# A change to a kernel

A Trainium2 kernel in raw Bass. Each change is traced through the code before it is run; then its result is given, and at the end why.

## The inputs

From the reference program:

~~~python
D_MODEL = 1024
BATCH = 1
SEQ = 256
DEPTH = 2
CTX_LEN = 256
GRID_W = 64
N_MIXERS = 4
Q_BLOCK = 128
ROPE_THETA = 10000.0
NORM_EPS = 1e-6
N_MOD = 9
D_FF = 2816
NEG_INF = -1e30
DA_QK_DIM = 64
DA_HEADS = D_MODEL // (2 * DA_QK_DIM)
DA_V_DIM = 2 * DA_QK_DIM
DA_QKV = 2 * DA_HEADS * 2 * DA_QK_DIM + DA_HEADS * DA_V_DIM
GA_HEAD_DIM = 128
GA_HEADS = D_MODEL // GA_HEAD_DIM
GA_KV_HEADS = 2
MLA_HEADS = 16
MLA_Q_RANK = 256
MLA_KV_RANK = 128
MLA_NOPE_DIM = 64
MLA_ROPE_DIM = 32
MLA_V_DIM = 64
SWA_HEAD_DIM = 64
SWA_HEADS = D_MODEL // SWA_HEAD_DIM
SWA_KV_HEADS = 2
WINDOW = 128
BAND = Q_BLOCK + 2 * WINDOW
DEPTH_2 = 1
HEAD_DIM = 64
DSA_GROUPS = ((128, 1), (512, 4), (2048, 16))
DSA_HEADS_PER_GROUP = 4
DSA_HEADS = DSA_HEADS_PER_GROUP * len(DSA_GROUPS)
MOBA_HEADS = 8
MOBA_BLOCK = 256
MOBA_TOPK = 3
MOBA_Q_CHUNK = 64
D_FF_2 = ((8 * D_MODEL // 3 + 127) // 128) * 128
DSA_WIDTH = DSA_HEADS * HEAD_DIM
MOBA_WIDTH = MOBA_HEADS * HEAD_DIM
EPS = 1e-6
NEG = -1e30
def setup_inputs(seed=0):
    out = dict(first_inputs(seed))
    for name, value in second_inputs(seed + 1).items():
        if name != "x":
            out[name + "_2"] = value
    return out
def setup_inputs(seed=0):
    import zlib
    import numpy as np
    out = dict(_drawn_inputs(seed))
    spreads = {}
    factors = {'da_subln': 4.321,
     'ga_q_norm': 8.0,
     'ga_k_norm': 8.0,
     'norm_ffn1_2': 8.0,
     'norm_mix_2': 8.0,
     'norm_ffn2_2': 23.447,
     'norm_final_2': 8.123}
    for name, (base, spread) in spreads.items():
        noise = np.random.default_rng([zlib.crc32(name.encode()), seed]).standard_normal(out[name].shape)
        drawn = base * np.exp(spread * noise) if base else spread * noise
        out[name] = __import__('jax').numpy.asarray(drawn.astype(out[name].dtype))
    for name, factor in factors.items():
        out[name] = (out[name] * factor).astype(out[name].dtype)
    return out
~~~

## The kernel

This version passes the check below. Parts that the changes do not touch are left out, as marked.

~~~python
import numpy as np
import concourse.bass as bass
import concourse.mybir as mybir
D = 1024
CH = D // 128
CTX, SEQ = 256, 256
TOK = CTX + SEQ
FULL, LAT = slice(0, TOK), slice(CTX, TOK)
DFF = 2816
FCH = DFF // 128
EPS = 1e-6
MASKED = -1e30
GRID_W = 64
THETA = 10000.0
RING = 6
AHEAD = 4
TW = 1024
DA_HEADS, DA_QK = 8, 64
GA_HEADS, GA_KV, GA_DIM = 8, 2, 128
# ... lines 20 to 28 left out
COL = {}
# ... lines 30 to 32 left out
    COL[_name] = _at
    _at += _n
NCOL = _at
# ... lines 36 to 39 left out
def halves(tok):
    return [LAT, slice(0, CTX)] if tok == FULL else [LAT]
def sub_blocks():
# ... lines 43 to 52 left out
    body_tiles = {"ffn": 2 * FCH, "da": 3 * DA_HEADS, "ga": 2 * GA_KV + GA_HEADS, "b2": 30 + 3 * CH}
    out, t, f, norms, sums, gated, pieces = [], 0, 0, 0, 0, 0, 0
    for n, (kind, tok_in, tok_out, layer, part) in enumerate(spec):
# ... lines 56 to 65 left out
        t = b["t_out"] + b["out_tiles"]
# ... lines 67 to 69 left out
    for b in out:
        if b["kind"] == "ffn":
            cols[b["t_out"]:b["t_out"] + 3 * CH] = [128 * (k1 - k0) for k0, k1 in out_parts("ffn")] * CH
        elif b["kind"] == "b2":
            cols[b["t_body"] + 32:b["t_out"]:3] = [6 * 128] * CH
# ... lines 75 to 89 stand in the diff
        nonlocal t, idx
        it = {"what": what, "s": s, "g": g, "tok": tok, "t": t, "idx": idx, "norm": False, "rope": False, **more}
        t, idx = t + 1, idx + 1
        return it
    if kind == "da":
# ... lines 95 to 113 stand in the diff
            ng = 3 if s < 2 else 1
            items = [item(w, s, g, LAT, par=s % 2) for g in range(ng) for w in "qkv"]
            sets.append({"s": s, "items": items, "q": items[0::3], "k": items[1::3], "v": items[2::3],
                         "units": [{"qt": qt, "j": j, "keys": 128 * (qt + 1), "ocol": (2 * j + qt) * 128}
                                   for j in (0, 1) for qt in (1, 0)]})
    for st in sets:
        st["first_unit"] = U
        for u in st["units"]:
# ... lines 122 to 127 stand in the diff
        nonlocal turns, ropes, norms, heads
        entry = [op, x, None]
        if op in ("ss", "rot", "vtr", "T", "oss"):
            entry[2] = turns
            turns += 1
        if op == "rot":
            ropes += 1
            x["rope_n"] = ropes
        if op == "ss":
            norms += 1
            x["norm_n"] = norms
        if op in ("ss", "vtr", "oss"):
            x["turn"] = entry[2]
        if op == "oss":
            heads += 1
        order.append(entry)
    def add_T(u):
        u["blocks"] = [(g, kt) for g in range(len(u["set"]["v"])) for kt in range(u["tiles"])]
# ... lines 146 to 154 left out
        it, _, k1 = part
# ... lines 156 to 159 left out
        op, it, _ = pending.pop(n)
# ... lines 161 to 164 left out
        for n, (_, _, due) in enumerate(pending):
# ... lines 166 to 168 left out
    def prepare_all(of):
        while True:
            n = next((n for n, (_, it, _) in enumerate(pending) if any(it is o for o in of)), None)
            if n is None:
                return
            prepare(n)
    def parts(s):
        if s >= len(sets):
# ... lines 177 to 187 stand in the diff
    if kind != "b2":
        lead += parts(ahead)[:CH // 2]
    for part in lead:
        begun.add(part[0]["idx"])
        add_part(part)
        prepare_due()
    units = [u for st in sets for u in st["units"]]
    if kind == "b2":
        filler = [(n, k, k + 2, 0) for n in range(2) for k in range(0, CH, 2)]
# ... lines 197 to 202 stand in the diff
        while count and len(filler) > kept and filler[0][3] <= done:
            add("early", filler.pop(0)[:3])
            clock += 1
            count -= 1
    LAG = 2
    for U in range(len(units) + LAG):
        done = heads
        u = units[U] if U < len(units) else None
        old = units[U - LAG] if U >= LAG else None
        mine = []
        if u:
# ... lines 214 to 220 stand in the diff
        if 1 <= U <= len(units):
            add("C", units[U - 1])
        for part in mine[:third]:
# ... lines 224 to 230 left out
        for part in mine[third:2 * third]:
            add_part(part)
        fill(fills)
        prepare_due()
        if old:
# ... lines 236 to 247 stand in the diff
            add_part(part)
            prepare_due()
        fill(fills)
# ... lines 251 to 253 left out
    prepare_all([it for _, it, _ in pending])
    kept = 0
    fill(len(filler))
    prepare_all([it for _, it, _ in pending])
    return order, idx, len(first)
def build(nc, A):
# ... lines 260 to 278 left out
    take, _ = region(H0)
    h = take("h", [CH, TOK])
    take, _ = region(U0)
    u_hi, u_lo = take("u_hi", [CH, TOK], F32R), take("u_lo", [CH, TOK], F32R)
    take, _ = region(U0)
    y = take("y", [CH, TOK])
    take, _ = region(U0)
    final = take("final", [CH, SEQ])
    take, _ = region(GU0)
    gu_hi, gu_lo = take("gu_hi", [FCH, TOK], F32R), take("gu_lo", [FCH, TOK], F32R)
    take, _ = region(GU0 + 4 * TOK * 4)
    first_a = take("first_a", [7, D])
    take, _ = region(GU0 + FCH * TOK * 4)
    first_b = take("first_b", [9, D])
    take, _ = region(U0)
    lam_t = take("lam_t", [2, DA_QK])
    take, _ = region(GU0 + (FCH - ADA_FREE) * TOK * 4)
    ada_hi = take("ada_hi", [2, D])
    take, _ = region(GU0 + (2 * FCH - ADA_FREE) * TOK * 4)
    ada_lo = take("ada_lo", [2, D])
    take, _ = region(U0 + CH * TOK * 4)
    ada_out = take("ada_out", [ADA_SLOTS, D])
    take, _ = region(GU0)
    v1 = take("v1", [4, TOK])
    take, at = region(GU0)
    q_st, k_st = take("q_st", [2, 768]), take("k_st", [2, 768])
# ... lines 305 to 311 left out
    o_hi, o_lo = take("o_hi", [CH, TOK], F32R), take("o_lo", [CH, TOK], F32R)
    o_raw, o_sq, rs = take("o_raw", [TOK]), take("o_sq", [TOK]), take("rs", [TOK])
    n_sq = take("n_sq", [2, TOK])
# ... lines 315 to 321 left out
    take, _ = region(MIX0 - (2 * SEQ + 2 * 768 + 2 * 768 + 2048) * 4)
    sig_a, sig_b, mg = take("sig_a", [2, SEQ]), take("sig_b", [2, SEQ]), take("mg", [2, SEQ])
    take, _ = region(RING0)
    w_raw, w_hi = take("w_raw", [RING, TW]), take("w_hi", [RING, TW], F32R)
    take, _ = region(RING0)
# ... lines 327 to 329 left out
    col = take("col", [NCOL])
    mcol = take("mcol", [2, 2 * MODS])
    a_col, g_col = take("a_col", [12, CH]), take("g_col", [12, CH])
    ones = take("ones", [128])
    rstd = take("rstd", [TOK])
    sqsum = rstd
    sq = take("sq", [2, TOK])
# ... lines 337 to 342 left out
    psum = nc.alloc_psum_tensor("psum", [128, 8, 512], F32)
    PVB, SUMS, RSTD = 2, 6, 7
    ITEM_BANKS = (2, 3, 4, 5)
    PAIR_BANKS = (2, 4, 0)
    TURN = (3, 7)
# ... lines 348 to 353 left out
    hi_ready, lo_ready, tile_used = sem("hi_ready"), sem("lo_ready"), sem("tile_used")
# ... lines 355 to 365 left out
    v1_ready, uhi_ready, ulo_ready = sem("v1_ready"), sem("uhi_ready"), sem("ulo_ready")
    silu_ready, g_ready, ghi_ready, gu_ready = sem("silu_ready"), sem("g_ready"), sem("ghi_ready"), sem("gu_ready")
    y_evac, ysq_ready, yacc_ready, yss_ready = sem("y_evac"), sem("ysq_ready"), sem("yacc_ready"), sem("yss_ready")
    sqsum_zero, ymul_ready = sem("sqsum_zero"), sem("ymul_ready")
    out_ready, out_done = sem("out_ready"), sem("out_done")
    MS = {}
    for kind in ("da", "ga", "b2"):
        MS[kind] = {name: sem(f"{kind}_{name}") for name in (
            "proj_evac", "turn_ready", "turn_free0", "turn_free1", "rs_ready", "normed", "qk_ready", "s_ready", "biased",
            "max_part", "max_ready", "exp_done", "recip", "comb_part", "pc_ready", "pv_ready", "osq_ready",
            "o_evac", "on_ready", "ohi_ready", "olo_ready")}
# ... lines 377 to 382 left out
        both = [(slice(0, CTX), 2 * b["layer"] + 1), (LAT, 2 * b["layer"])]
# ... lines 384 to 399 left out
    def sq_of(c, tok):
        return sq[:, c % 2, tok]
    def tail_of(b, half):
# ... lines 403 to 408 stand in the diff
            splits = [x for x in BLOCKS if x["split"] and x["n"] < b["n"]]
            return lat_done, sum(len(tail_of(x, LAT)) for x in splits) + tail_of(b, LAT).index(i) + 1
        parts = len(out_parts(b["kind"]))
        return tile_used, b["t_out"] + parts * (j + 1)
# ... lines 413 to 419 stand in the diff
    def item_bank(it, n_first):
        return ITEM_BANKS[it["idx"]] if it["idx"] < n_first else it["idx"] % 2
    plans = {b["kind"]: mixer_plan(b["kind"], b["t_body"]) for b in BLOCKS if b["kind"] != "ffn"}
# ... lines 423 to 428 stand in the diff
    def latents(it):
        n = width(it["tok"])
        off = it.get("place", it["g"]) * SEQ + n - SEQ
        return (q_st if it["what"] == "q" else k_st)[:, it["par"], off:off + SEQ]
    def v_tile(it, kt):
        off = it["g"] * SEQ + kt * 128
        return v_st[:, it["par"], off:off + 128]
    def scores_of(kind, u):
        b0 = 4 + 2 * (u["U"] % 2)
        if kind == "da":
# ... lines 439 to 445 stand in the diff
    def slope_col(kind, u, g):
        s = u["set"]["s"]
# ... lines 448 to 457 left out
    def _(sp):
        sp.dma_start(silu_t[:, :, :], A["cond_t"]).then_inc(cond_in, 16)
        sp.dma_start(silu_c[:, :, :], A["cond"]).then_inc(consts_in, 16)
        sp.dma_start(col[:, :], A["columns"]).then_inc(consts_in, 16)
# ... lines 462 to 466 left out
        def load(src, t):
            if t >= RING:
                sp.wait_ge(tile_used, t - RING + 1)
            sp.dma_start(w_raw[:, t % RING, 0:COLS[t]], src).then_inc(raw_landed[t % RING], 16)
# ... lines 471 to 479 left out
        for b in BLOCKS:
            t0 = b["t_body"]
            if b["kind"] == "ffn":
                first, body_steps, out_tiles = b["ada"]
# ... lines 484 to 499 left out
                        sp.wait_ge(tile_used, b["t_out"])
# ... lines 501 to 516 left out
        for half in range(2):
# ... lines 518 to 536 left out
    def _(act):
# ... lines 538 to 546 left out
        def heads_to(t):
            while made[0] <= min(t, N_TILES - 1):
                head(made[0])
                made[0] += 1
        def refill(t):
            heads_to(t + AHEAD)
        def rstd_of(out, ss, scale, ready, freed=None, log=None):
            log = out if log is None else log
            ln = scalar.activation(log, ss, ACT.Ln, bias=eps, scale=scale)
            if freed is not None:
                ln.then_inc(*freed[:1], 1)
                act.wait_ge(*freed)
            else:
                ln.then_inc(ln_done, 1)
                logs[0] += 1
                act.wait_ge(ln_done, logs[0])
            scalar.activation(out, log, ACT.Exp, scale=-0.5).then_inc(ready, 1)
# ... lines 564 to 611 left out
        def piece_square(b, i):
            _, tok, bank = b["pieces"][i]
# ... lines 614 to 651 left out
                refill(up)
            scalar.preload_act_table_set(EXP_SET)
        def output(b):
# ... lines 655 to 661 stand in the diff
                        if i == mine[-2 if b["kind"] == "ffn" else -4]:
                            heads_to(t_end - 1)
                        piece_square(b, i)
# ... lines 665 to 682 left out
        def mixer(b):
            kind = b["kind"]
            S = MS[kind]
            order, _, n_first = plans[kind]
            scale = {"da": DA_QK ** -0.5, "ga": GA_DIM ** -0.5, "b2": 1.0}[kind]
            normed, last_oss = 0, None
            ss_turn = {}
            def evacuate(x):
                tile_done(x["t"])
# ... lines 692 to 709 stand in the diff
                        evacuate(x[0])
                elif op == "ss":
                    act.wait_ge(S["turn_ready"], turn + 1)
# ... lines 713 to 716 left out
                elif op == "S":
# ... lines 718 to 722 left out
                    for m in range(2 if kind == "da" else 1):
                        if kind == "da":
                            src = scores_of(kind, x)[:, m, :]
                        else:
                            src = scores_of(kind, x) if kind == "ga" else sbias[:, U % 2, 0:n]
                        scalar.activation(prob[:, U % 2, m * 512:m * 512 + n], src, ACT.Exp,
                                          bias=stat[:, U % 4, 2 + m:3 + m], scale=scale,
                                          accum_out=stat[:, U % 4, 4 + m:5 + m]).then_inc(S["exp_done"], 1)
                elif op == "T":
                    u, a, e = x
# ... lines 733 to 746 stand in the diff
                        for j in range(2):
                            p = slice(64 * j, 64 * j + 64)
                            last = scalar.activation(y_hi[p, s, :], psum[p, PVB, 256 * j:256 * j + 256], ACT.Copy)
# ... lines 750 to 758 stand in the diff
            for j in range(CH):
                for n, sig in ((0, sig_a), (1, sig_b)):
                    tile_done(t0 + 3 * j + n)
# ... lines 762 to 777 left out
    def _(dve):
        vec = nc.vector
# ... lines 780 to 782 left out
        vec.memset(ones[:, :], 1.0).then_inc(set_up, 1)
# ... lines 784 to 851 left out
        def v_part(nb, p, tok, c, r=None):
# ... lines 853 to 873 left out
        def piece(b, i):
            j, tok, bank = b["pieces"][i]
# ... lines 876 to 939 left out
        def ffn_body(b):
            tok, f = b["tok"], b["f"]
            n0, first, _ = b["ada"]
            for m in range(FCH):
# ... lines 944 to 952 left out
                dve.wait_ge(tile_used, b["t_body"] + 2 * m + 2)
# ... lines 954 to 960 left out
        def output(b):
            n, tok = b["n"], b["tok_out"]
            if b["layer"] is None:
                nb = BLOCKS[n + 1] if n + 1 < len(BLOCKS) else END
                weight = 1.0 if b["part"] == 1 else 0.5
                for i, (j, _, bank) in enumerate(b["pieces"]):
                    dve.wait_ge(*piece_end(b, i))
                    vec.scalar_tensor_tensor(out=h[:, j, tok], in0=psum[:, bank, tok], scalar=weight,
                                             in1=h[:, j, tok], op0=ALU.mult, op1=ALU.add).then_inc(h_ready, 1)
                    if j:
                        hacc(nb, 0, LAT, j - 1)
                return
            vec.memset(sqsum[:, tok], 0.0).then_inc(sqsum_zero, 1)
# ... lines 974 to 980 stand in the diff
                        ada_tile_in(n1 + x, x % ADA_SLOTS)
                        ada(ada_tile("output", x % ADA_SLOTS), n1 + x, 0)
# ... lines 983 to 985 left out
        def mixer(b):
# ... lines 987 to 994 left out
            def combine(u):
# ... lines 996 to 1001 left out
                if U >= 2:
                    dve.wait_ge(S["turn_ready"], t_turn[U - 2] + 1)
                out = pcomb[:, U % 2, 0:n]
                if kind != "da":
                    vec.tensor_scalar(out, prob[:, U % 2, 0:n], stat[:, U % 4, 6:7], None, ALU.mult).then_inc(S["pc_ready"], 1)
# ... lines 1007 to 1018 left out
            for op, x, turn in order:
# ... lines 1020 to 1023 left out
                    vec.scalar_tensor_tensor(out=item_stage(x), in0=item_stage(x), scalar=gain, in1=rs[:, x["tok"]],
                                             op0=ALU.mult, op1=ALU.mult).then_inc(S["normed"], 1)
# ... lines 1026 to 1035 left out
                elif op == "vtr":
                    dve.wait_ge(S["turn_ready"], turn + 1)
                    n = width(x["tok"])
                    vec.tensor_copy(v_st[:, x["par"], x["g"] * SEQ:x["g"] * SEQ + n], psum[:, TURN[turn % 2], 0:n])\
                       .then_inc(turn_freed(S, turn)[0], 1)
                elif op == "C":
                    combine(x)
                elif op == "S":
# ... lines 1044 to 1046 left out
                    if kind == "b2":
# ... lines 1048 to 1051 left out
                        for g in range(ng):
                            vec.scalar_tensor_tensor(out=sbias[:, U % 2, g * n:g * n + n], in0=dist[:, d0 + g * n:d0 + g * n + n],
                                                     scalar=slope_col(kind, x, g), in1=scores_of(kind, x)[:, g * n:g * n + n],
                                                     op0=ALU.mult, op1=ALU.add).then_inc(S["biased"], 1)
# ... lines 1056 to 1058 left out
                        src = sbias[:, U % 2, 0:ng * n]
                    else:
                        src = scores_of(kind, x)
                    vec.tensor_reduce(stat[:, U % 4, 0:maps], src, AX.X, ALU.max, negate=True).then_inc(S["max_part"], 1)
                    dve.wait_ge(S["max_part"], U + 1)
                    vec.tensor_scalar(stat[:, U % 4, 2:2 + maps], stat[:, U % 4, 0:maps], scale, None, ALU.mult)\
                       .then_inc(S["max_ready"], 1)
                elif op == "T":
# ... lines 1067 to 1079 stand in the diff
                    if kind == "ga":
                        vec.tensor_tensor(o_lo[:, s, LAT], psum[:, pv_bank(kind, s), LAT], o_hi[:, s, LAT].bitcast(F32), ALU.subtract)\
                           .then_inc(S["olo_ready"], 1)
                    else:
                        for j in range(2):
                            p = slice(64 * j, 64 * j + 64)
                            last = vec.tensor_tensor(y_lo[p, s, :], psum[p, PVB, 256 * j:256 * j + 256],
# ... lines 1087 to 1098 stand in the diff
            for j in range(CH):
                bank = 4 * (j % 2)
                dve.wait_ge(sig_ready, 2 * j + 2)
                dve.wait_ge(tile_used, t0 + 3 * j + 3)
# ... lines 1103 to 1106 left out
                vec.tensor_tensor(mg[:, j % 2, :], sig_a[:, j % 2, :], sig_b[:, j % 2, :], ALU.add).then_inc(gate_sum, 1)
# ... lines 1108 to 1127 left out
    def _(pe):
        mm = nc.tensor.matmul
        pe.wait_ge(set_up, 2)
        def blocks(slot, out, moving, ks, first=0, start=True, stop=True, ready=None, rest_ready=None):
            for n, k in enumerate(ks):
                if ready is not None:
                    ready(k)
                w = slice((first + n) * 128, (first + n + 1) * 128)
                x_hi, x_lo = moving(k)
                mm(out, w_hi[:, slot, w], x_hi, start=start and n == 0, stop=False)
                mm(out, w_lo[:, slot, w], x_hi, start=False, stop=False)
                if rest_ready is not None:
                    rest_ready(k)
                last = mm(out, w_hi[:, slot, w], x_lo, start=False, stop=stop and n == len(ks) - 1)
            return last
        def split(t):
            pe.wait_ge(lo_ready, t + 1)
            return t % RING
# ... lines 1146 to 1153 left out
        def h_sum(nb, p):
            tok = halves(FULL)[p]
            pe.wait_ge(hacc_ready, (CH - 1) * (nb["np"] + p + 1))
            mm(psum[:, SUMS, tok], ones[:, :], sq_of(CH - 1, tok), start=True, stop=True).then_inc(hss_ready, 1)
# ... lines 1158 to 1162 left out
        def u_chunk(b, p):
            return {"ready": lambda k: pe.wait_ge(uhi_ready, u_count(b, p, k)),
                    "rest_ready": lambda k: pe.wait_ge(ulo_ready, u_count(b, p, k))}
        def first_phase(b, tiles, extra=()):
            before = BLOCKS[b["n"] - 1] if b["n"] else None
            split = before is not None and before["split"]
            parts = halves(b["tok"])
            waited = set()
            def run(p, t, bank, ks):
                if p == 0 and t not in waited:
                    waited.add(t)
                    pe.wait_ge(lo_ready, t + 1)
                half = parts[p]
                return blocks(t % RING, psum[:, bank, half], normed(half), ks, first=ks[0], start=ks[0] == 0,
                              stop=ks[-1] == CH - 1, **u_chunk(b, p))
# ... lines 1178 to 1184 stand in the diff
                    last.then_inc(tile_used, count)
            for a, e in ((0, 2), (2, 4)):
                if a and split:
                    pe.wait_ge(y_evac, before["pc"] + len(before["pieces"]) - 2)
# ... lines 1189 to 1200 left out
            for n, (t, bank, _) in enumerate(extra):
                if split and n == 0:
                    pe.wait_ge(y_evac, before["pc"] + len(before["pieces"]))
# ... lines 1204 to 1208 left out
            full = [(n, t, bank) for n, (t, bank, tok) in enumerate(tiles) if tok == b["tok"]]
            for k in range(6):
                for n, t, bank in full:
# ... lines 1212 to 1219 stand in the diff
                pe.wait_ge(first_sq, c + 1)
                mm(psum[:, SUMS, :], ones[:, :], sq[:, c % 2, :], start=c == 0, stop=c == CH - 1).then_inc(first_sum, 1)
# ... lines 1222 to 1232 left out
            for k in range(CH):
                if k + 1 < CH:
                    shift(k + 1)
                for t, bank, tok in tiles:
# ... lines 1237 to 1240 left out
                    if k == CH - 1:
                        last.then_inc(tile_used, 1)
        def ffn_body(b):
            tok, t0 = b["tok"], b["t_body"]
            tiles = [(t0 + n, pair_bank(n // 2) + n % 2, tok) for n in range(6)]
# ... lines 1246 to 1251 left out
            for m in range(3 if tok == FULL and b["n"] else 2, FCH):
                pe.wait_ge(g_ready, FCH * b["f"] + m)
                for n in range(2):
                    blocks(split(t0 + 2 * m + n), psum[:, pair_bank(m) + n, tok], normed(tok), range(CH)).then_inc(tile_used, 1)
            pe.wait_ge(g_ready, FCH * b["f"] + 20 + PAIR0)
        def output(b):
            n = b["n"]
            parts = out_parts(b["kind"])
            if b["kind"] == "ffn":
                ready = lambda k: pe.wait_ge(gu_ready, FCH * b["f"] + k + 1 + PAIR0)
                moving = lambda tok: lambda k: (gu_hi[:, k, tok], gu_lo[:, k, tok])
            elif b["kind"] == "b2":
                ready = lambda k: pe.wait_ge(merged_ready, max(k, CH - 2) + 1 + PAIR0)
# ... lines 1265 to 1276 stand in the diff
                        pe.wait_ge(h_ready, CH * b["rp"] + prev + 1)
                    else:
                        pe.wait_ge(y_evac, b["pc"] + prev + 1)
                for p, (k0, k1) in enumerate(parts):
                    t = b["t_out"] + len(parts) * j + p
# ... lines 1282 to 1288 stand in the diff
                            if i in late and hook[0] == late.index(i) and k0 < hook[1] < k1:
                                blocks(slot, psum[:, bank, tok], moving(tok), range(at, hook[1]), first=at - k0,
                                       start=at == 0, stop=False)
# ... lines 1292 to 1295 left out
                    if not (b["split"] and tok == LAT):
                        last.then_inc(tile_used, 1)
                    elif ends:
                        last.then_inc(lat_done, 1)
        def mixer(b):
            kind = b["kind"]
            S = MS[kind]
            order, n_items, n_first = plans[kind]
# ... lines 1304 to 1306 left out
            def item_ready(it):
                if it["rope"]:
                    pe.wait_ge(S["qk_ready"], it["rope_n"])
                else:
                    pe.wait_ge(S["proj_evac"], it["idx"] + 1)
            def turn_wait(turn):
                if turn == 0:
                    pe.wait_ge(S["proj_evac"], 2)
                if turn >= 2:
# ... lines 1316 to 1322 stand in the diff
                        pe.wait_ge(S["proj_evac"], x["idx"] - 1)
                    slot = split(x["t"]) if k0 == 0 else x["t"] % RING
                    last = blocks(slot, psum[:, item_bank(x, n_first), x["tok"]], normed(x["tok"]), range(k0, k1), first=k0,
                                  start=k0 == 0, stop=k1 == CH)
                    if k1 == CH:
                        last.then_inc(tile_used, 1)
                elif op == "ss":
                    pe.wait_ge(S["proj_evac"], x["idx"] + 1)
                    turn_wait(turn)
                    mm(psum[:, TURN[turn % 2], x["tok"]], ones[:, :], n_sq[:, x["idx"] % 2, x["tok"]], start=True, stop=True)\
                        .then_inc(S["turn_ready"], 1)
                elif op == "rot":
                    if x["norm"]:
                        pe.wait_ge(S["normed"], x["norm_n"])
                    else:
                        pe.wait_ge(S["proj_evac"], x["idx"] + 1)
                    turn_wait(turn)
                    mm(psum[:, TURN[turn % 2], 0:SEQ], rot, latents(x), start=True, stop=True).then_inc(S["turn_ready"], 1)
                elif op == "vtr":
                    pe.wait_ge(S["proj_evac"], x["idx"] + 1)
                    turn_wait(turn)
                    src = item_stage(x)
# ... lines 1345 to 1347 left out
                    last.then_inc(S["turn_ready"], 1)
                elif op == "S":
                    U, st, n = x["U"], x["set"], x["keys"]
                    if U == 0:
                        pe.wait_ge(S["proj_evac"], n_first)
# ... lines 1353 to 1378 left out
                elif op == "T":
                    u, a, e = x
                    pe.wait_ge(S["pc_ready"], u["U"] + 1)
                    turn_wait(turn)
# ... lines 1383 to 1385 left out
                    last.then_inc(S["turn_ready"], 1)
                elif op == "PV":
                    st, U = x["set"], x["U"]
                    done = x["turns"] + [it["turn"] for it in st["v"]]
                    for bank in range(2):
                        if any(n % 2 == bank for n in done):
                            pe.wait_ge(*turn_freed(S, max(n for n in done if n % 2 == bank)))
                    if U == st["first_unit"] and st["s"]:
                        if kind == "ga":
                            if st["s"] > 1:
                                pe.wait_ge(S["olo_ready"], st["s"] - 1)
                        elif kind == "da":
                            pe.wait_ge(S["o_evac"], st["s"])
                            pe.wait_ge(S["osq_ready"], st["s"])
# ... lines 1400 to 1406 stand in the diff
                    d, k0, k1 = x
                    if d + k0 == 0:
                        pe.wait_ge(S["proj_evac"], n_items)
                    if kind == "b2":
# ... lines 1411 to 1413 left out
                        if k1 == CH:
                            last.then_inc(tile_used, 1)
                    else:
# ... lines 1417 to 1428 stand in the diff
            def chunk(j, early=False):
                bank = 4 * (j % 2)
                if not early:
                    pe.wait_ge(merged_ready, j + 1)
                    for n in range(2):
                        t = t0 + 3 * j + n
                        blocks(split(t), psum[:, bank + n, 0:SEQ], normed(LAT), range(CH)).then_inc(tile_used, 1)
                slot = split(t0 + 3 * j + 2)
                if early:
                    pe.wait_ge(MS["b2"]["olo_ready"], 6)
                blocks(slot, psum[:, bank + 2, 0:SEQ], branch, range(0, 2))
                blocks(slot, psum[:, bank + 3, 0:SEQ], branch, range(2, 6), first=2).then_inc(tile_used, 1)
# ... lines 1441 to 1462 left out
def _tables():
# ... lines 1464 to 1469 left out
    def rope(dim):
# ... lines 1471 to 1484 left out
    parts = []
    for qt in range(2):
        parts += [d[qt * 128:qt * 128 + 128, 0:128 * (qt + 1)] for d in dsa]
    for qt in range(2):
# ... lines 1489 to 1494 left out
def kernel(**inputs):
    import concourse.bacc as bacc
    from concourse.bass_utils import run_bass_kernel_spmd
    I = {k: np.asarray(v) for k, v in inputs.items()}
    tables, dist, slopes = _tables()
    col = np.concatenate([
# ... lines 1501 to 1505 left out
    X = {"columns": col, "tables": tables, "dist": dist}
# ... lines 1507 to 1514 left out
    for f in range(6):
        X[f"ffn_in{f}"] = _tiles(win[f]).reshape(2, FCH, 128, TW).transpose(1, 0, 2, 3).reshape(2 * FCH, 128, TW)
        X[f"ffn_out{f}"] = _tiles(wout[f])
# ... lines 1518 to 1525 stand in the diff
                     + [18 + 4 * w + c for c in range(4) for w in range(3)]]
    X["b2_gate"] = w2[30:46].reshape(2, CH, 128, TW).transpose(1, 0, 2, 3)
# ... lines 1528 to 1539 left out
~~~

## The check

Each version is built for the chip and then run in the instruction-level simulator with its race detector on. The run must end, and the outputs must be finite and agree with the reference within bounds. A version can fail by a data race, a semaphore race, a deadlock, NaN or inf, wrong values, a read of memory that it has not written, or a refusal by the build. The simulator fills memory that was never written with NaN and refuses most reads of bytes that still belong to an earlier tile.

## Change 1, to the kernel above

~~~diff
--- before.py
+++ after.py
@@ -75,15 +75,19 @@
     return out, cols
 def out_pieces(kind, tok):
     if tok == LAT:
-        return [(j, LAT, {"ffn": 4 + j % 2, "b2": j % 2, "ga": (0, 1, 4, 5)[j % 4]}[kind]) for j in range(CH)]
-    first, banks = (6, (4, 5, 0, 1)) if kind == "ffn" else (2, (4, 5, 0, 1))
-    tail = [(j, half) for half in halves(FULL) for j in range(first, CH)]
-    return [(j, FULL, 4 + j % 2 if kind == "ffn" else j) for j in range(first)] \
-        + [(j, half, banks[i % 4]) for i, (j, half) in enumerate(tail)]
+        banks = {"ffn": (4, 5), "b2": (0, 1), "ga": (0, 1, 2, 4, 5, 0, 1, 4)}[kind]
+        return [(j, LAT, banks[j % len(banks)]) for j in range(CH)]
+    if kind == "ffn":
+        tail = [(j, half) for half in halves(FULL) for j in range(6, CH)]
+        return [(j, FULL, 4 + j % 2) for j in range(6)] + [(j, half, (4, 5, 0, 1)[i]) for i, (j, half) in enumerate(tail)]
+    ctx = slice(0, CTX)
+    return [(2, LAT, 4), (3, LAT, 5), (0, FULL, 0), (1, FULL, 1)] \
+        + [(j, LAT, 4 + j % 2) for j in range(4, CH)] + [(j, ctx, (0, 1, 4, 5)[j % 4]) for j in range(2, CH)]
 def out_parts(kind):
     return [(0, 8), (8, 15), (15, 22)] if kind == "ffn" else [(0, 8)]
-FILL_UNITS = 3
-FILL_KEPT = {"da": 4, "ga": 2, "b2": 0}
+FILL_UNITS = {"da": 1, "ga": 3, "b2": 3}
+FILL_KEPT = {"da": 0, "ga": 3, "b2": 0}
+EARLY = {"da": 2, "ga": 3, "b2": 2}
 def mixer_plan(kind, t0):
     sets, t, idx, U = [], t0, 0, 0
     def item(what, s, g, tok, **more):
@@ -95,19 +99,16 @@
         for h in range(DA_HEADS):
             items = [item("q", h, 0, FULL, rope=True, par=h % 2), item("k", h, 0, FULL, rope=True, par=h % 2),
                      item("v", h, 0, FULL, par=h % 2)]
+            tiles = (2, 0, 3, 1) if h < DA_HEADS - 1 else (2, 3, 0, 1)
             sets.append({"s": h, "items": items, "q": items[:1], "k": items[1:2], "v": items[2:],
-                         "units": [{"qt": qt, "keys": keys, "ocol": qt * 128} for qt, keys in
-                                   ((2, TOK), (0, CTX), (3, TOK), (1, CTX))]})
+                         "units": [{"qt": qt, "keys": TOK if qt >= 2 else CTX, "ocol": qt * 128} for qt in tiles]})
     elif kind == "ga":
-        kv = None
+        kv = [[item("k", g, 0, FULL, norm=True, rope=True, par=g), item("v", g, 0, FULL, par=g)] for g in range(GA_KV)]
         for h in range(GA_HEADS):
             g = h // (GA_HEADS // GA_KV)
-            items = []
-            if h % (GA_HEADS // GA_KV) == 0:
-                kv = [item("k", h, 0, FULL, norm=True, rope=True, par=g % 2), item("v", h, 0, FULL, par=g % 2)]
-                items += kv
+            items = [it for pair in kv for it in pair] if h == 0 else []
             items.append(item("q", h, 0, LAT, norm=True, rope=True, par=0, place=h % 3))
-            sets.append({"s": h, "items": items, "q": items[-1:], "k": kv[:1], "v": kv[1:],
+            sets.append({"s": h, "items": items, "q": items[-1:], "k": kv[g][:1], "v": kv[g][1:],
                          "units": [{"qt": qt, "keys": TOK, "ocol": qt * 128} for qt in (2, 3)]})
     else:
         for s in range(6):
@@ -122,6 +123,14 @@
             u.update(U=U, set=st, tiles=u["keys"] // 128)
             U += 1
         st["last_unit"] = U - 1
+        if kind == "da" and st["s"] == DA_HEADS - 1:
+            st["outs"] = [{"s": st["s"], "tok": LAT, "after": U - 3}, {"s": st["s"], "tok": slice(0, CTX), "after": U - 1}]
+        else:
+            st["outs"] = [{"s": st["s"], "tok": FULL if kind == "da" else LAT, "after": U - 1}]
+    for n, x in enumerate(x for st in sets for x in st["outs"]):
+        x["n"] = n
+    for n, it in enumerate(it for st in sets for it in st["items"] if it["norm"]):
+        it["sq"] = n
     order, turns, ropes, norms, clock, pending = [], 0, 0, 0, 0, []
     heads = done = 0
     def add(op, x):
@@ -177,11 +186,12 @@
             return []
         return [(it, k, k + 2) for it in sets[s]["items"] if it["idx"] not in begun for k in range(0, CH, 2)]
     ahead = 2 if kind == "ga" else 1
-    first = [it for st in sets for it in st["items"]][:3 if kind == "ga" else 4]
-    begun = set(it["idx"] for it in first)
-    add("first", first)
+    items = [it for st in sets for it in st["items"]]
+    first, extra = items[:4], items[4:4 if kind == "b2" else 5]
+    begun = set(it["idx"] for it in first + extra)
+    add("first", (first, extra))
     clock += 16
-    for it in first:
+    for it in sorted(first + extra, key=lambda it: it["s"]) if kind == "ga" else first + extra:
         if it["norm"] or it["rope"] or it["what"] == "v":
             pending.append(("ss" if it["norm"] else "rot" if it["rope"] else "vtr", it, clock))
     lead = [part for s in range(ahead) for part in parts(s)]
@@ -197,6 +207,7 @@
     else:
         last = sets[-1]["s"]
         filler = [(d, k, min(k + 2, last), min(k + 2, last)) for k in range(0, last, 2) for d in range(2)]
+        filler += [(d, k, min(k + 2, last), last) for d in range(2, EARLY[kind]) for k in range(0, last, 2)]
     kept = FILL_KEPT[kind]
     def fill(count):
         nonlocal clock
@@ -214,7 +225,7 @@
             st = u["set"]
             nxt, n, nu = parts(st["s"] + ahead), U - st["first_unit"], len(st["units"])
             mine = nxt[n * len(nxt) // nu:(n + 1) * len(nxt) // nu]
-        fills = 1 if not mine and U >= len(units) - FILL_UNITS else 0
+        fills = 1 if not mine and U >= len(units) - FILL_UNITS[kind] else 0
         third = -(-len(mine) // 3)
         if old:
             add_T(old)
@@ -236,12 +247,14 @@
             if old["U"] == old["set"]["first_unit"]:
                 prepare_all(old["set"]["v"])
             add("PV", old)
-            if old["U"] == old["set"]["last_unit"]:
-                if old["set"]["s"]:
-                    prepare_all(sets[old["set"]["s"] - 1:old["set"]["s"]])
-                add("O", old["set"])
+            for x in old["set"]["outs"]:
+                if x["after"] != old["U"]:
+                    continue
+                if x["s"]:
+                    prepare_all(sets[x["s"] - 1]["outs"])
+                add("O", x)
                 if kind == "da":
-                    pending.append(("oss", old["set"], clock + 2))
+                    pending.append(("oss", x, clock + 2))
                 else:
                     heads += 1
         for part in mine[2 * third:]:
@@ -403,6 +416,8 @@
         return [i for i, (_, tok, _) in enumerate(b["pieces"]) if tok == half]
     def bank_before(b, i):
         return max((k for k in range(i) if b["pieces"][k][2] == b["pieces"][i][2]), default=None)
+    def late_of(b):
+        return tail_of(b, halves(FULL)[1])
     def piece_end(b, i):
         j, tok, _ = b["pieces"][i]
         if b["split"] and tok == LAT:
@@ -413,7 +428,7 @@
     LATE = {"ffn": {"m": 0, "v3": 1}, "da": {"r1": 0, "r4": 1, "m": 2, "v0": 3, "v2": 4, "v4": 5}}
     def late_piece(b, point):
         n = LATE[b["kind"]].get(point) if b["split"] else None
-        return None if n is None else tail_of(b, halves(FULL)[1])[n]
+        return None if n is None else late_of(b)[n]
     HEADS_AT = {"r3": 0, "r6": 1, "m": 2, "v0": 3, "v4": 4, "v7": 5}
     def pair_bank(m):
         return PAIR_BANKS[m % 3]
@@ -423,6 +438,8 @@
     def item_stage(it):
         n = width(it["tok"])
         off = it.get("place", it["g"]) * SEQ
+        if it["what"] == "v" and it["g"] == 0 and it["s"] == 1 and it["idx"] == 3:
+            return q_st[:, 1, 0:n]
         if it["what"] == "v":
             return vT[:, off:off + n]
         return (q_st if it["what"] == "q" else k_st)[:, it["par"], off:off + n]
@@ -439,7 +456,9 @@
             return psum[:, 4:6, 0:u["keys"]]
         n = u["keys"] * len(u["set"]["v"])
         return psum[:, b0:b0 + 2, :].rearrange("p a b -> p (a b)")[:, 0:n]
-    def pv_bank(kind, s):
+    def pv_bank(kind, s, tok=LAT):
+        if kind == "da" and s == DA_HEADS - 1 and tok != LAT:
+            return SUMS
         return 5 if kind == "ga" and s % 2 else PVB
     def turn_freed(S, turn):
         return S[f"turn_free{turn % 2}"], turn // 2 + 1
@@ -655,7 +674,7 @@
             parts, pieces = out_parts(b["kind"]), b["pieces"]
             t_end = b["t_out"] + b["out_tiles"]
             if b["split"]:
-                mine = [i for i, (_, tok, _) in enumerate(pieces) if tok != halves(FULL)[1]]
+                mine = [i for i in range(len(pieces)) if i not in late_of(b)]
                 for i in mine:
                     j, tok, _ = pieces[i]
                     if tok == LAT:
@@ -692,18 +711,18 @@
                 src = psum[:, item_bank(x, n_first), x["tok"]]
                 dst = item_stage(x)
                 if x["norm"]:
-                    if x["idx"] - 2 in ss_turn:
-                        act.wait_ge(S["turn_ready"], ss_turn[x["idx"] - 2] + 1)
-                    ss_turn[x["idx"]] = x["turn"]
+                    if x["sq"] >= 2:
+                        act.wait_ge(S["turn_ready"], ss_turn[x["sq"] - 2] + 1)
+                    ss_turn[x["sq"]] = x["turn"]
                     scalar.activation(dst, src, ACT.Copy)
-                    scalar.activation(n_sq[:, x["idx"] % 2, x["tok"]], src, ACT.Square).then_inc(S["proj_evac"], 1)
+                    scalar.activation(n_sq[:, x["sq"] % 2, x["tok"]], src, ACT.Square).then_inc(S["proj_evac"], 1)
                 else:
                     s = HEAD64 ** -0.5 if kind == "b2" and x["what"] == "q" else 1.0
                     scalar.activation(dst, src, ACT.Copy, scale=s).then_inc(S["proj_evac"], 1)
                 refill(x["t"])
             for op, x, turn in order:
                 if op == "first":
-                    for it in x:
+                    for it in x[0] + x[1]:
                         evacuate(it)
                 elif op == "proj":
                     if x[2] == CH:
@@ -733,14 +752,17 @@
                     act.wait_ge(S["turn_ready"], turn + 1)
                     scalar.activation(probT[:, u["U"] % 2, a * 128:e * 128], psum[:, TURN[turn % 2], 0:(e - a) * 128],
                                       ACT.Copy).then_inc(turn_freed(S, turn)[0], 1)
+                    if kind == "da" and u["set"]["s"] == DA_HEADS - 1:
+                        heads_to(min(b["t_out"] + 4 + u["U"] - u["set"]["first_unit"], b["t_out"] + RING - 1))
                 elif op == "O":
-                    act.wait_ge(S["pv_ready"], x["last_unit"] + 1)
-                    s = x["s"]
+                    act.wait_ge(S["pv_ready"], x["after"] + 1)
+                    s, tok = x["s"], x["tok"]
                     if kind == "da":
                         if last_oss is not None:
                             act.wait_ge(S["turn_ready"], last_oss + 1)
-                        last_oss = x["turn"]
-                        scalar.activation(o_sq[:, :], psum[:, PVB, :], ACT.Square).then_inc(S["osq_ready"], 1)
+                        if tok == FULL:
+                            last_oss = x["turn"]
+                        scalar.activation(o_sq[:, tok], psum[:, pv_bank(kind, s, tok), tok], ACT.Square).then_inc(S["osq_ready"], 1)
                     elif kind == "ga":
                         scalar.activation(o_hi[:, s, LAT], psum[:, pv_bank(kind, s), LAT], ACT.Copy).then_inc(S["ohi_ready"], 1)
                     else:
@@ -750,9 +772,10 @@
                         last.then_inc(S["ohi_ready"], 1)
                 elif op == "oss":
                     act.wait_ge(S["turn_ready"], turn + 1)
-                    rstd_of(rs[:, :], psum[:, TURN[turn % 2], :], 1.0 / 128, S["rs_ready"], turn_freed(S, turn))
-                    act.wait_ge(S["on_ready"], x["s"] + 1)
-                    scalar.activation(o_hi[:, x["s"], :], o_raw[:, :], ACT.Copy).then_inc(S["ohi_ready"], 1)
+                    tok = x["tok"]
+                    rstd_of(rs[:, tok], psum[:, TURN[turn % 2], tok], 1.0 / 128, S["rs_ready"], turn_freed(S, turn))
+                    act.wait_ge(S["on_ready"], x["n"] + 1)
+                    scalar.activation(o_hi[:, x["s"], tok], o_raw[:, tok], ACT.Copy).then_inc(S["ohi_ready"], 1)
         def gates(b):
             scalar.preload_act_table_set(SIG_SET)
             t0 = b["t_body"] + 30
@@ -974,7 +997,7 @@
             dve.wait_ge(sqsum_zero, n + 1)
             n1 = b["ada"][0] + 4 * b["ada"][1]
             for i, (j, part, _) in enumerate(b["pieces"]):
-                if b["split"] and part == halves(FULL)[1]:
+                if b["split"] and i in late_of(b):
                     continue
                 if b["ada"][2] and j < len(ADA_OUT) and part == FULL:
                     for x in range(sum(ADA_OUT[:j]), sum(ADA_OUT[:j + 1])):
@@ -1067,13 +1090,13 @@
                     u, _, _ = x
                     t_turn[u["U"]] = u["turn"]
                 elif op == "O":
-                    dve.wait_ge(S["pv_ready"], x["last_unit"] + 1)
-                    s = x["s"]
+                    dve.wait_ge(S["pv_ready"], x["after"] + 1)
+                    s, tok = x["s"], x["tok"]
                     if kind == "da":
-                        dve.wait_ge(S["osq_ready"], s + 1)
+                        dve.wait_ge(S["osq_ready"], x["n"] + 1)
                         if s:
                             dve.wait_ge(S["olo_ready"], s)
-                        vec.tensor_scalar(o_raw[:, :], psum[:, PVB, :], col[:, COL["subln"]:COL["subln"] + 1],
+                        vec.tensor_scalar(o_raw[:, tok], psum[:, pv_bank(kind, s, tok), tok], col[:, COL["subln"]:COL["subln"] + 1],
                                           1.0 - LAMBDA_INIT, ALU.mult, ALU.mult).then_inc(S["o_evac"], 1)
                         continue
                     dve.wait_ge(S["ohi_ready"], s + 1)
@@ -1087,12 +1110,12 @@
                                                      y_hi[p, s, :].bitcast(F32), ALU.subtract)
                         last.then_inc(S["olo_ready"], 1)
                 elif op == "oss":
-                    s = x["s"]
-                    dve.wait_ge(S["rs_ready"], s + 1)
-                    dve.wait_ge(S["o_evac"], s + 1)
-                    vec.tensor_tensor(o_raw[:, :], o_raw[:, :], rs[:, :], ALU.mult).then_inc(S["on_ready"], 1)
-                    dve.wait_ge(S["ohi_ready"], s + 1)
-                    vec.tensor_tensor(o_lo[:, s, :], o_raw[:, :], o_hi[:, s, :].bitcast(F32), ALU.subtract)\
+                    s, n, tok = x["s"], x["n"], x["tok"]
+                    dve.wait_ge(S["rs_ready"], n + 1)
+                    dve.wait_ge(S["o_evac"], n + 1)
+                    vec.tensor_tensor(o_raw[:, tok], o_raw[:, tok], rs[:, tok], ALU.mult).then_inc(S["on_ready"], 1)
+                    dve.wait_ge(S["ohi_ready"], n + 1)
+                    vec.tensor_tensor(o_lo[:, s, tok], o_raw[:, tok], o_hi[:, s, tok].bitcast(F32), ALU.subtract)\
                        .then_inc(S["olo_ready"], 1)
         def gates(b):
             t0 = b["t_body"] + 30
@@ -1178,7 +1201,7 @@
             def ends(n, p):
                 if p == len(parts) - 1:
                     full = [i for i, (_, _, tok) in enumerate(tiles) if tok == b["tok"]]
-                    return len(tiles) - n if n == full[-1] else 1
+                    return len(tiles) - n + sum(tok == LAT for _, _, tok in extra) if n == full[-1] else 1
                 return 0
             def done(last, count):
                 if count:
@@ -1212,8 +1235,9 @@
                     run(1, t, bank, [k])
             for n, t, bank in full:
                 done(run(1, t, bank, range(6, CH)), ends(n, 1))
-            for t, bank, _ in extra:
-                run(1, t, bank, range(CH)).then_inc(tile_used, 1)
+            for t, bank, tok in extra:
+                if tok != LAT:
+                    run(1, t, bank, range(CH)).then_inc(tile_used, 1)
         def start_phase(b, tiles):
             pe.wait_ge(silu_t_ready, 1)
             for c in range(CH):
@@ -1265,12 +1289,14 @@
                 moving = lambda tok: lambda k: (mg_hi[:, k, :], mg_lo[:, k, :])
             else:
                 ready = lambda k: pe.wait_ge(MS[b["kind"]]["olo_ready"], k + 1)
+                if b["kind"] == "da":
+                    ctx_ready = lambda k: pe.wait_ge(MS["da"]["olo_ready"], k + 2)
                 moving = lambda tok: lambda k: (o_hi[:, k, tok], o_lo[:, k, tok])
-            late = tail_of(b, halves(FULL)[1]) if b["split"] else []
+            late = late_of(b) if b["split"] else []
             y_hook = {"ffn": (0, 3), "da": (0, 3)}.get(b["kind"])
             h_hook = {"ffn": (1, 11), "da": (4, 6)}.get(b["kind"])
             for i, (j, tok, bank) in enumerate(b["pieces"]):
-                early = b["kind"] in ("da", "ga") and i < 2
+                early = b["kind"] in ("da", "ga") and j < EARLY[b["kind"]]
                 prev = bank_before(b, i)
                 if prev is not None:
                     if b["layer"] is None:
@@ -1282,7 +1308,7 @@
                     ends = p == len(parts) - 1
                     if early:
                         last = blocks(t % RING, psum[:, bank, tok], moving(tok), [CH - 1], first=CH - 1, start=False,
-                                      ready=ready)
+                                      ready=ctx_ready if tok == FULL else ready)
                     else:
                         slot, at = split(t), k0
                         for hook, run in ((y_hook, lambda: y_sum(b, 0)), (h_hook, lambda: h_sum(BLOCKS[n + 1], 0))):
@@ -1316,7 +1342,7 @@
                     pe.wait_ge(*turn_freed(S, turn - 2))
             for op, x, turn in order:
                 if op == "first":
-                    first_phase(b, [(it["t"], item_bank(it, n_first), it["tok"]) for it in x])
+                    first_phase(b, *([(it["t"], item_bank(it, n_first), it["tok"]) for it in part] for part in x))
                 elif op == "proj":
                     x, k0, k1 = x
                     if x["idx"] >= n_first + 2 and k0 == 0:
@@ -1400,7 +1426,8 @@
                         else:
                             pe.wait_ge(S["olo_ready"], st["s"])
                     for n, (g, kt) in enumerate(x["blocks"]):
-                        last = mm(psum[:, pv_bank(kind, st["s"]), x["ocol"]:x["ocol"] + 128], v_tile(st["v"][g], kt),
+                        half = FULL if kind != "da" else LAT if x["qt"] >= 2 else slice(0, CTX)
+                        last = mm(psum[:, pv_bank(kind, st["s"], half), x["ocol"]:x["ocol"] + 128], v_tile(st["v"][g], kt),
                                   probT[:, U % 2, n * 128:(n + 1) * 128], start=n == 0, stop=n == len(x["blocks"]) - 1)
                     last.then_inc(S["pv_ready"], 1)
                 elif op == "early":
@@ -1417,12 +1444,14 @@
                         t = b["t_out"] + d
                         pe.wait_ge(S["olo_ready"], k1)
                         tok = b["tok_out"]
-                        blocks(t % RING if k0 else split(t), psum[:, b["pieces"][d][2], tok],
+                        bank = next(bank for j, _, bank in b["pieces"] if j == d)
+                        blocks(t % RING if k0 else split(t), psum[:, bank, tok],
                                lambda k: (o_hi[:, k, tok], o_lo[:, k, tok]), range(k0, k1), first=k0, start=k0 == 0, stop=False)
                 elif op == "oss":
-                    pe.wait_ge(S["osq_ready"], x["s"] + 1)
+                    pe.wait_ge(S["osq_ready"], x["n"] + 1)
                     turn_wait(turn)
-                    mm(psum[:, TURN[turn % 2], :], ones[:, :], o_sq[:, :], start=True, stop=True).then_inc(S["turn_ready"], 1)
+                    tok = x["tok"]
+                    mm(psum[:, TURN[turn % 2], tok], ones[:, :], o_sq[:, tok], start=True, stop=True).then_inc(S["turn_ready"], 1)
         def gates(b):
             t0 = b["t_body"] + 30
             branch = lambda k: (y_hi[:, k, :], y_lo[:, k, :])
@@ -1518,8 +1547,7 @@
     X["da_in"] = _tiles(I["da_w_in"][0]).reshape(3, DA_HEADS, 128, TW).transpose(1, 0, 2, 3).reshape(3 * DA_HEADS, 128, TW)
     X["da_out"] = _tiles(I["da_w_out"][0])
     ga = _tiles(I["ga_w_in"][0])
-    per = GA_HEADS // GA_KV
-    X["ga_in"] = ga[[n for g in range(GA_KV) for n in (GA_HEADS + g, GA_HEADS + GA_KV + g, *range(per * g, per * g + per))]]
+    X["ga_in"] = ga[[n for g in range(GA_KV) for n in (GA_HEADS + g, GA_HEADS + GA_KV + g)] + list(range(GA_HEADS))]
     X["ga_out"] = _tiles(I["ga_w_out"][0])
     w2 = _tiles(I["w_in_2"][0])
     X["b2_qkv"] = w2[[6 * w + 2 * g + s for s in range(2) for g in range(3) for w in range(3)]
~~~

### Trace

1. Diff hunks in order.
- `out_pieces`: new order and banks for the split da output; ga LAT banks become (0,1,2,4,5,0,1,4). `EARLY` is a new table, `FILL_UNITS` becomes a table, and `FILL_KEPT` gets new values.
- `mixer_plan`: da head 7 visits query tiles (2,3,0,1). ga emits k0,v0,k1,v1,q0 in set 0. `outs`, `n` and `sq` are new.
- `first` becomes (4 items, extra), `filler` grows, fills go by kind, and "O" runs per out.
- `late_of` is new. `item_stage` puts one v in `q_st[:, 1]`. `pv_bank` sends the da head 7 context to SUMS.
- ACT: `n_sq` is indexed by `sq`, heads are made in T, O and oss are halved. DVE: O and oss are halved.
- PE: `ends` counts LAT extras, `ctx_ready`, early by `j`, first with extras, PV bank by half, early bank lookup, oss halved.
- Host: `ga_in` order becomes k0,v0,k1,v1,q0..q7.

2. da output pieces. The order is (2,LAT,4),(3,LAT,5),(0,FULL,0),(1,FULL,1),(4..7,LAT,4/5), then six context pieces. Early sums for d=0,1 go to banks 0 and 1 through `next(bank for j, _, bank ... if j == d)`, and `early` tests `j < EARLY`, so the finishing pass finds the same banks. `late_of` gives six indices, matching da's `LATE` entries 0..5. Tiles t_out..t_out+5 fit the ring of 6. Tiles t_out+6 and +7 need tile_used t_out+1 and +2, which the FULL pieces at places 2 and 3 give before j=6,7 are reached. No cycle there.

3. da head 7. LAT out has n=7 and context out has n=8. Does the first FULL piece read context columns too early? Its `ctx_ready` with k=7 waits `olo_ready` 9, while LAT pieces wait for 8. The counts match nine outs. Context PV goes to bank 6, and O reads `pv_bank(kind, s, tok)`, the same bank. Both halves of `o_sq`, `o_raw` and `rs` are disjoint. ACT waits for head 6's oss before either square, and DVE waits `olo_ready` 7 before either o_raw write. A later `y_sum` in SUMS comes behind the FULL pieces on PE. Closed by the wait for 9.

4. da first items: q0,k0,v0,q1 in banks 2..5, extra k1 (idx 4) in bank 4%2=0. idx 5 takes bank 1 without an evacuation wait, and idx 6 waits `proj_evac` 5, which frees bank 0. Consistent.

5. ga first items: k0 idx 0, v0 idx 1, k1 idx 2, v1 idx 3, extra q0 idx 4. `item("k", g, 0, ...)` gives s=g, g=0, par=g. The host list gives tiles k0,v0,k1,v1,q0.., the same order. v1 satisfies `s == 1 and idx == 3`, so its staging is `q_st[:, 1, 0:512]`; q items use par 0 only, so no clash, and vtr reads through `item_stage` as well. In da, idx 3 is q1, and in b2 idx 3 is also a q, so the condition touches ga only.

6. ga tile count: the last full tile n=3 increments by 4-3+1=2, covering the LAT extra q0, whose own increment is removed. The lines that run q0's LAT part are left out.

7. The square buffer. `x["sq"]` in ga runs k0=0, k1=1, q0=2, q1=3, q2=4 over the set items. ACT now writes `n_sq[:, x["sq"] % 2, x["tok"]]`. The reader is PE's ss, outside every hunk: `mm(psum[:, TURN[turn % 2], x["tok"]], ones[:, :], n_sq[:, x["idx"] % 2, x["tok"]], ...)`. Do the two indices agree?
- k0: sq 0 → 0, idx 0 → 0. Equal.
- k1: sq 1 → 1, idx 2 → 0. Different.
- q0: sq 2 → 0, idx 4 → 0. Equal.
- q1: sq 3 → 1, idx 5 → 1. Equal; later q's keep idx = sq+2, hence equal, up to q7 (sq 9, idx 11).
So k1's squares land in slot 1, and PE sums slot 0.

8. What does slot 0 hold at k1's ss? ACT evacuates k0 (FULL squares into slot 0), then k1 into slot 1, then q0 into slot 0, LAT columns, after `turn_ready` reaches k0's ss. The pending list is sorted by s: k0, v0, q0, k1, v1, so q0's ss, which waits `proj_evac` 5, stands before k1's. PE then reads k0's squares in columns 0..255 and q0's in 256..511. Everything is written and finite, so no unwritten read and no NaN.

9. Is the read raced instead? The next write of slot 0 is q2's (sq 4), which waits only for q0's ss turn. But `evacuate` first calls `tile_done(x["t"])`, following q2's last projection part. The lead is q1's four parts then q2's four, with `prepare_due()` after each. All five first preparations are due at clock 16, so k1's ss should be issued around the fourth part, before q2 ends. The Trainium skill's TensorE page states that MATMULs start and complete in program order, so q2's tile_used would follow the k1 read. `prepare_due`'s body is partly left out, but even if it delayed k1's ss past q2's last part, this would not be a race: q1's evacuation (sq 3), which ACT runs before q2's, waits for k1's ss turn. Either way it is left ordered.

10. Deadlock question: q1's evacuation (sq 3) waits for k1's ss turn. PE's k1 ss waits `proj_evac` 3 and a turn two back, likely v0's vtr on DVE or q0's ss on ACT, placed before q1's evacuation. No cycle in that order.

11. Effect: k1 is multiplied by an rstd from another vector's mean square, token by token. K of group 1 serves heads 4..7. `ga_q_norm` and `ga_k_norm` carry a factor 8 each, so scores are large and the softmax sharp; even a several-percent scale error per key changes weights strongly. The error reaches the output through the ga projection and is not undone by any later line.

12. Remaining places. ga output banks (0,1,2,4,5,0,1,4): early d=0,1,2 use banks 0,1,2. Early d=2 shares bank 2 with PV of even heads, but its filler entry is gated by `done` ≥ 7, with the last head 7 in bank 5, and PE waits `olo_ready` for its k1 (2 first, at issue after head 6's O is planned). The guard for head 6's bank 2 read may sit in left-out lines 1417 onward; `olo_ready` 2 alone does not cover it, but `FILL_KEPT` and the PV wait on head 7, `olo_ready` ≥ 6 only, leave this a weaker suspicion of a race. For head 7, its first PV waits `olo_ready` st["s"]-1 = 6, not 7. This depends on timing; the printed lines do not settle where the fill falls.

13. Weighing: the index mismatch for k1 is certain on every schedule and comes at the start of ga; the bank 2 reuse is only possible. The forecast is finite but wrong values, with a data race as the second candidate.

Verdict before the run: it gives wrong values (chance of passing: 4 in 100).

### Result

The version failed with a data race.

~~~text
PsumBankConflict: PSUM bank conflict (core 0): PE WRITE(psum) and the earlier DVE READ(psum) both use PSUM bank 5, partitions 0-31, and nothing orders them: the earlier instruction is DVE instruction #858 and engine PE is only synchronized with DVE instructions through #857.
Prior Instruction I-7609 : DVE TensorScalarPtr out=[dt.float32@y_52_set+3584:[[4096, 128], [1, 256]]] in=[dt.float32@psum_set+2560:[[4096, 128], [1, 256]], dt.float32@g_col_94_set+39:[[96, 128], [1, 1]]] op0=AluOpType.mult reverse0=False op1=AluOpType.bypass reverse1=False apply_transpose=False is_tensor_scalar_addr=False is_scalar_tensor_tensor=False is_tensor_tensor_scan=False negate_second_output=False  update:S[y_evac]++1
Current Instruction I-14507 :  PE Matmult wait:S[uhi_ready]>=33 out=[dt.float32@psum_set+2816:[[4096, 128], [1, 256]]] in=[dt.float32r@u_hi_50_set+256:[[4096, 128], [1, 256]], dt.float32r@w_hi_88_set+1024:[[6144, 128], [1, 128]]] start_tensor_calc=True stop_tensor_calc=False tile_size=(128, 128) tile_position=(0, 0) 
~~~

## Trying a fix

PE's `psum_set+2816` is 5*512+256, so bank 5 from column 256. DVE read `psum_set+2560`, the same bank from column 0, and wrote `y_52_set+3584`, which is 7*512: chunk 7, context. Change 1 gives context pieces 2 to 7 banks 4,5,0,1,4,5 through `(0, 1, 4, 5)[j % 4]`; before it they had 0,1,4,5,0,1. `first_phase` waits for `y_evac` up to `len(before["pieces"]) - 2` before tiles 2 and 3, which use banks 4 and 5, and for all pieces only at `extra`. The last two pieces must therefore lie in banks 0 and 1. `(4, 5, 0, 1)[j % 4]` restores that without a later wait. Also mended is step 7's mismatch: ACT writes `n_sq` by `sq`, while PE reads it by `idx`.

~~~diff
--- before.py
+++ after.py
@@ -83,5 +83,5 @@
     ctx = slice(0, CTX)
     return [(2, LAT, 4), (3, LAT, 5), (0, FULL, 0), (1, FULL, 1)] \
-        + [(j, LAT, 4 + j % 2) for j in range(4, CH)] + [(j, ctx, (0, 1, 4, 5)[j % 4]) for j in range(2, CH)]
+        + [(j, LAT, 4 + j % 2) for j in range(4, CH)] + [(j, ctx, (4, 5, 0, 1)[j % 4]) for j in range(2, CH)]
 def out_parts(kind):
     return [(0, 8), (8, 15), (15, 22)] if kind == "ffn" else [(0, 8)]
@@ -1356,5 +1356,5 @@
                     pe.wait_ge(S["proj_evac"], x["idx"] + 1)
                     turn_wait(turn)
-                    mm(psum[:, TURN[turn % 2], x["tok"]], ones[:, :], n_sq[:, x["idx"] % 2, x["tok"]], start=True, stop=True)\
+                    mm(psum[:, TURN[turn % 2], x["tok"]], ones[:, :], n_sq[:, x["sq"] % 2, x["tok"]], start=True, stop=True)\
                         .then_inc(S["turn_ready"], 1)
                 elif op == "rot":
~~~

Pieces 4 and 5, the last in banks 4 and 5, are now covered by the wait for all but two, and pieces 6 and 7 by the full wait. `bank_before` derives the other waits from the same list, so no count moves. With `sq` on both sides k1's sum reads its own squares. The remaining risk is a second fault in the reordered ga mixer, whose left-out lines may still count by `idx`. Chance of passing: 72 in 100.

The patched version passed the check.

The run confirms the two patched lines together; neither was run alone, and the patched version was not run on a chip. The patch cures the bank order, adds no wait and gives up no part of the change. "The last two pieces must therefore lie in banks 0 and 1" is too strong: a wait for all pieces before tiles 2 and 3 would also order them. "So no count moves" is false: the waits of four context pieces on `y_evac` do move, because `prev + 1` follows the new banks. Chunks 2 and 3 now wait for 3 and 4 in place of 7 and 8, and chunks 4 and 5 for 7 and 8 in place of 3 and 4, each counted from `b["pc"]`. Each still waits for the last piece in its own bank. The call that hands the ffn tiles to `first_phase` is in left-out lines; that tiles 2 and 3 come after the short wait is read from the printed `tiles` list, and the bank 5 in the message agrees. No further place shows in the printed code.

## Why change 1 failed

The rule is set by the code: a wait that leaves the last two evacuations uncounted is sound if those pieces avoid the banks written before the full wait; otherwise some other wait must order their reads before those writes. Before the change `banks[i % 4]` met it, with i = 10 and 11 in banks 0 and 1.

For `n_sq` the rule is that writer and reader take the slot from the same index; before the change both used `idx`.

The Trainium skill's PSUM page says that two engines in one bank and quadrant at once collide even at disjoint columns, with error 1004 and mostly wrong reads.

The trace in hindsight. Step 2 is where it failed. It listed "then six context pieces" without their banks, checked early sums and ring tiles, and closed with "No cycle there". That the banks were free when the next block started was assumed. Computing `(0, 1, 4, 5)[j % 4]` for j = 6 and 7, and setting it beside `len(before["pieces"]) - 2` and `pair_bank(n // 2) + n % 2`, shows the conflict.

Step 7 holds: the `n_sq` mismatch for k1 is in the code, and the patched version reads `x["sq"] % 2`. It sits in ga; the race was reported first, and the mismatch's effect was not run in isolation. Step 13's ranking missed the earlier fault.

Step 12's bank 2 suspicion closes on printed lines. In `filler`, the d = 0 and 1 entries with k = 6 come before any d = 2 entry and wait `olo_ready` for 7, which covers head 6's reads on the same PE queue.

To carry over. When a change reorders or rebanks a block's output pieces, write out the bank of each of the last pieces and compare it with every wait in the next block that counts evacuations short of the full number, and with the banks written after that wait. A shared bank needs another wait that orders the read first.
